# A change to a kernel

A Trainium2 kernel in Tile. Each change is traced through the code before it is run; then its result is given, and at the end why.

## The inputs

From the reference program:

~~~python
D_MODEL = 1024
BATCH = 1
SEQ = 256
DEPTH = 2
GRID_W = 64
CTX_LEN = 256
N_MIXERS = 2
RET_HEADS = 4
RET_QK_DIM = D_MODEL // RET_HEADS
RET_V_DIM = 2 * D_MODEL // RET_HEADS
RET_CHUNK = 128
NAT_HEAD_DIM = 32
NAT_HEADS = D_MODEL // NAT_HEAD_DIM
NAT_WIN_ROWS = 8
NAT_WIN_COLS = 16
MLP_HIDDEN = 4 * D_MODEL
ROPE_BASE = 10000.0
LN_EPS = 1e-5
DN_ALPHA = (2.0 * DEPTH) ** 0.25
DN_BETA = (8.0 * DEPTH) ** -0.25
N_RET_LAYERS = (DEPTH + 1) // 2
N_NAT_LAYERS = DEPTH // 2
PLE_DIM = 256
D_FF = 2752
M_HEADS = 4
M_HEAD_DIM = 256
M_WIDTH = M_HEADS * M_HEAD_DIM
M_CHUNK = 64
CONV_K = 4
A_Q_HEADS = 16
A_KV_HEADS = 4
A_HEAD_DIM = 64
A_GROUP = A_Q_HEADS // A_KV_HEADS
A_WIDTH = A_Q_HEADS * A_HEAD_DIM
A_KV_WIDTH = A_KV_HEADS * A_HEAD_DIM
WINDOW = 128
A_BLOCK = 128
EPS = 1e-6
N_IN = 4 * M_WIDTH + 2 * M_HEADS + A_WIDTH + 2 * A_KV_WIDTH + 2 * D_MODEL
_drawn_inputs = setup_inputs
def setup_inputs(seed=0):
    out = dict(first_inputs(seed))
    for name, value in second_inputs(seed + 1).items():
        if name != "x":
            out[name + "_2"] = value
    return out
def setup_inputs(seed=0):
    import zlib
    import numpy as np
    out = dict(_drawn_inputs(seed))
    spreads = {}
    factors = {'ada_b': 3.061,
     'nat_rpb': 8.0,
     'ffn1_norm_2': 3.969,
     'mix_norm_2': 3.4,
     'm_conv_b_2': 52.312,
     'm_igate_b_2': 200.0,
     'm_out_norm_2': 5.407,
     'a_q_norm_2': 8.0,
     'a_k_norm_2': 8.0,
     'a_sinks_2': 39.318,
     'ffn2_norm_2': 4.056,
     'ple_norm_2': 36.355}
    for name, (base, spread) in spreads.items():
        noise = np.random.default_rng([zlib.crc32(name.encode()), seed]).standard_normal(out[name].shape)
        drawn = base * np.exp(spread * noise) if base else spread * noise
        out[name] = jnp.asarray(drawn.astype(out[name].dtype))
    for name, factor in factors.items():
        out[name] = (out[name] * factor).astype(out[name].dtype)
    return out
~~~

## The kernel

This version passes the check below. Parts that the changes do not touch are left out, as marked.

~~~python
from contextlib import ExitStack
import numpy as np
import concourse.bass as bass
import concourse.tile as tile
from concourse import mybir
F32 = mybir.dt.float32
F32R = mybir.dt.float32r
I32 = mybir.dt.int32
ACTF = mybir.ActivationFunctionType
ALU = mybir.AluOpType
AX = mybir.AxisListType
PSUM = bass.MemoryType.PSUM
P = 128
D = 1024
NK = 8
FF = 2752
NEG = -1.0e30
ALPHA = float(np.float32(4.0 ** 0.25))
RET = {"s8": 12, "s4": 5, "s2": 9, "s1": 2}
NAT = {"hT": 4, "vc": 1, "vw": 2, "st": 2, "u8": 2, "u6": 4, "nb": 3, "s2": 3}
MIX = {"s8": 13, "s4": 1, "s2": 9, "s1": 2}
class Stream:
    def __init__(self, ap):
        self.ap, self.at = ap, 0
    def take(self, n):
        src = self.ap[self.at:self.at + P * n].rearrange("(p e) -> p e", p=P)
        self.at += P * n
        return src
class Kern:
    def __init__(self, ctx, tc, a):
        self.tc, self.nc, self.a = tc, tc.nc, a
        self.fixed = False
        pool = lambda n, **k: ctx.enter_context(tc.tile_pool(name=n, bufs=1, **k))
        self.cp = pool("cp")
        self.wp = pool("wp")
        self.ps = pool("ps", space=PSUM)
        self.dp = pool("dp", space=bass.MemoryType.DRAM)
        self.tin = pool("tin")
        self.phase = ctx.enter_context(ExitStack())
    def const(self, name, shape, src=None, tag=None):
        t = self.cp.tile(shape, F32, tag=tag or "c_" + name, name="c_" + name)
        self.nc.sync.dma_start(out=t, in_=self.a[name] if src is None else src)
        return t
    def S(self, tag, shape, dt=F32, name=None):
        name = name or tag
        return self.sb.tile(shape, dt, tag=tag, name=name, bufs=self.bufs[tag])
    def X(self, name, shape=None):
        return self.cp.tile(shape or [P, D], F32, tag="xc", name=name, bufs=3)
    def space(self, name, bufs):
        self.bufs = bufs
        self.phase.close()
        self.sb = self.phase.enter_context(self.tc.tile_pool(name=name, bufs=1, reuse_waits="tile"))
    def tiny(self, name, w=1, dt=F32, rows=P, bufs=None):
        if bufs:
            return self.tin.tile([rows, w], dt, tag="t_" + name, name="t_" + name, bufs=bufs)
        return self.tin.tile([rows, w], dt, tag="tiny", name="t_" + name, bufs=24)
    def acc(self, shape=None, tag="A"):
        return self.ps.tile(shape or [P, 512], F32, tag="ps" + tag, name="ps" + tag, bufs={"A": 4, "B": 2}[tag])
    def tp(self, shape=None):
        return self.ps.tile(shape or [P, 4, P], F32, tag="tp", name="tp", bufs=2)
    def rows(self, src, n=D, tag="s4"):
        t = self.S(tag, [P, n], name="row")
        self.nc.sync.dma_start(out=t, in_=src.partition_broadcast(P))
        return t
    def copy(self, out, in_, scale=None):
        if scale is None:
            self.nc.scalar.activation(out=out, in_=in_, func=ACTF.Copy)
        else:
            self.nc.scalar.activation(out=out, in_=in_, func=ACTF.Copy, scale=scale)
    def tt(self, out, a, b, op):
        return self.nc.vector.tensor_tensor(out=out, in0=a, in1=b, op=op)
    def ts(self, out, a, s1, op0, s2=None, op1=None):
        if s2 is None:
            self.nc.vector.tensor_scalar(out=out, in0=a, scalar1=s1, scalar2=None, op0=op0)
        else:
            self.nc.vector.tensor_scalar(out=out, in0=a, scalar1=s1, scalar2=s2, op0=op0, op1=op1)
    def stt(self, out, a, s, b, op0, op1):
        self.nc.vector.scalar_tensor_tensor(out=out, in0=a, scalar=s, in1=b, op0=op0, op1=op1)
    def split(self, hi, lo, src):
        self.copy(hi, src)
        return self.tt(lo, src, hi.bitcast(F32), ALU.subtract)
    def piece(self, st, kts, n):
        nc = self.nc
        e = kts * n
        raw = self.wp.tile([P, 2048], F32, tag="raw", name="raw", bufs=2)
        nc.sync.dma_start(out=raw[:, :e], in_=st.take(e))
        parts = []
        nh = 2 if kts > 1 else 1
        h = e // nh
        for i in range(nh):
            hi = self.wp.tile([P, 1024], F32R, tag="hi", name="hi", bufs=5)
            lo = self.wp.tile([P, 1024], F32R, tag="lo", name="lo", bufs=5)
            self.split(hi[:, :h], lo[:, :h], raw[:, i * h:i * h + h])
            parts.append((hi, lo))
        kh = kts // nh
        def get(k):
            hi, lo = parts[k // kh]
            o = (k % kh) * n
            return hi[:, o:o + n], lo[:, o:o + n]
        return get
    def mm(self, out, lhsT, rhs, start=True, stop=True):
        self.pin(self.nc.tensor.matmul(out, lhsT, rhs, start=start, stop=stop))
    def mm3(self, out, sh, sl, mh, ml, start, stop):
        self.mm(out, sh, mh, start, False)
        self.mm(out, sh, ml, False, False)
        self.mm(out, sl, mh, False, stop)
    def transpose(self, out, in_):
        self.pin(self.nc.tensor.transpose(out, in_, self.ident))
    def pin(self, ins):
        if self.fixed:
            self.tc.keep_in_program_order(ins)
    def rsqrt(self, v, nm, w=1, e=None):
        e = e or (self.nc.gpsimd if w == 1 else self.nc.vector)
        j = self.tiny(nm + "j", w, I32)
# ... lines 115 to 130 left out
    def to_T(self, src, xh, xl, tt, ks):
        o = slice(tt * P, tt * P + P)
        for g in range(0, len(ks), 4):
            k = ks[g:g + 4]
            n = len(k)
            ps = self.tp()
            for j in range(n):
                self.nc.tensor.transpose(ps[:, j, :], src[:, (g + j) * P:(g + j) * P + P], self.ident)
            self.split(xh[:, k[0]:k[0] + n, o], xl[:, k[0]:k[0] + n, o], ps[:, :n, :])
# ... lines 140 to 154 left out
    def gemm_tok(self, st, kt, act, kr, done, width=D):
        nn = width // 512
        pd = [[self.acc(tag=g) for _ in range(nn)] for g in "BA"]
        npc = kt // 2
        def run(i, tt, pc):
            o = slice(tt * P, tt * P + P)
            for k in range(2):
                kk = 2 * i + k
                r = kr(kk)
                ah, al = act(kk)
                wh, wl = pc(k)
                for n in range(nn):
                    m = slice(n * 512, n * 512 + 512)
                    self.mm3(pd[tt][n], ah[:r, o], al[:r, o], wh[:r, m], wl[:r, m], kk == 0, kk == kt - 1)
# ... lines 169 to 174 left out
        for tt in range(2):
            for i, pc in last:
                run(i, tt, pc)
            for n in range(nn):
                done(tt, n, pd[tt][n])
    def ws(self, ps, pc, m, w, xh, xl, ts):
        c = slice(m * P, m * P + w)
        for k in range(NK):
            wh, wl = pc(k)
            self.mm3(ps, wh[:, c], wl[:, c], xh[:, k, ts], xl[:, k, ts], k == 0, k == NK - 1)
    def wm(self, ps, pc, n, xh, xl, tt, kts=NK, k0=0, kt=NK):
        o = slice(tt * P, tt * P + P)
        for k in range(kts):
            wh, wl = pc(k)
            self.mm3(ps, xh[:, k0 + k, o], xl[:, k0 + k, o], wh[:, :n], wl[:, :n], k0 + k == 0, k0 + k == kt - 1)
    def new_x(self, name="x"):
        tag = "s8" if "s8" in self.bufs else "u8"
        return tuple(self.S(tag, [P, NK, 256], F32R, name=name + x) for x in "hl")
    def ada_setup(self):
        nc = self.nc
        c = self.const("cT", [P, NK, 2])
        th = self.cp.tile([P, NK, 2], F32, name="c_th")
        self.cst = self.cp.tile([P, NK, 32], F32, name="c_st")
        nc.vector.memset(self.cst, 0.0)
        nc.scalar.activation(out=th, in_=c, func=ACTF.Tanh, scale=0.5)
        self.stt(th, th, 1.0, c, ALU.add, ALU.mult)
        self.ts(self.cst[:, :, 0:2], th, 0.5, ALU.mult)
    def ada_w(self, L, kind, c, tag="s8"):
        n = 4 if tag == "s8" else 2
        w = []
        for k in range(0, NK, n):
            t = self.S(tag, [P, n, 512], name="adaw")
            i = (kind * 2 + c) * 2 + k // 4
            src = self.a["ada_w"][L, i * P * 2048:(i + 1) * P * 2048].rearrange("(p k n) -> p k n", p=P, k=4)
            self.nc.sync.dma_start(out=t, in_=src[:, k % 4:k % 4 + n, :])
            w += [t[:, i, :] for i in range(n)]
        return w
    def ada(self, L, kind, c, out=None, w=None, tag="s4"):
        w = w or self.ada_w(L, kind, c, tag)
        ps = self.acc()
# ... lines 215 to 225 left out
        else:
            o = slice(c * 512, c * 512 + 512)
            b = self.rows(self.a["ada_b"][L, kind * D + c * 512:kind * D + c * 512 + 512], 512, "s2")
            for r in range(2 - L):
                p2 = self.acc(tag="B")
                self.mm(p2, self.selr[:, r, :], s)
                self.tt(out[:, r, o], p2, b, ALU.add)
    def ada_rows(self, L, kind, out, tag="s4"):
        return [lambda c=c: self.ada(L, kind, c, out, tag=tag) for c in range(2)]
    def ada_cols(self, L, kinds):
        return [lambda k=k, c=c: self.ada(L, k, c) for k in kinds for c in range(2)]
    def fill(self, n=1):
        for _ in range(n):
            if self.work:
                self.work.pop(0)()
    def ln_pair(self, L, i, tag="s8"):
        t = self.S(tag, [P, 2, D], name="lnr")
        self.nc.sync.dma_start(out=t[:, 0], in_=self.a["ln_g"][L, i].partition_broadcast(P))
        self.nc.sync.dma_start(out=t[:, 1], in_=self.a["ln_b"][L, i].partition_broadcast(P))
        return t
    def ln(self, t):
# ... lines 247 to 257 left out
        for n in range(2):
            o = slice(n * 512, n * 512 + 512)
            nc.scalar.activation(out=t[:, o], in_=t[:, o], func=ACTF.Identity, scale=r, bias=m)
    def mod_T(self, t, G, B, hh, hl, o):
        nc = self.nc
        for g in range(2):
# ... lines 264 to 274 left out
    def fold(self, lnc, L, i, kind, r):
        g, b = lnc[:, L, i, 0, :], lnc[:, L, i, 1, :]
        mL = self.mod[L if kind else L + 1]
        sh, sc = mL[:, 3 * (kind > 0) + 0, :, r], mL[:, 3 * (kind > 0) + 1, :, r]
        G = self.tiny(f"G{r}", 8, bufs=1)
        B = self.tiny(f"B{r}", 8, bufs=1)
        self.tt(G, g, sc, ALU.mult)
        self.tt(B, b, sc, ALU.mult)
        self.tt(B, B, sh, ALU.add)
        return G, B
    def new_T(self, T, name):
        tag = "s8" if "s8" in self.bufs else "hT"
        return tuple([self.S(tag, [P, 4, T], F32R, name=name + x) for _ in range(2)] for x in "hl")
    def wm4(self, ps, pcs, n, hh, hl, o):
        for k in range(NK):
            wh, wl = pcs[k // 4](k % 4)
            self.mm3(ps, hh[k // 4][:, k % 4, o], hl[k // 4][:, k % 4, o], wh[:, :n], wl[:, :n], k == 0, k == NK - 1)
    def ws4(self, ps, pc, m, hh, hl, o):
        c = slice(m * P, m * P + P)
        for k in range(NK):
            wh, wl = pc(k)
            self.mm3(ps, wh[:, c], wl[:, c], hh[k // 4][:, k % 4, o], hl[k // 4][:, k % 4, o], k == 0, k == NK - 1)
    def decays(self):
        nc, a = self.nc, self.a
        lg = self.cp.tile([P, 8], F32, name="c_lg")
# ... lines 300 to 322 left out
    def retention(self, x_in):
        nc, a = self.nc, self.a
        hh, hl = self.new_T(512, "rT")
# ... lines 326 to 348 left out
        acc = [self.X("acc") for _ in range(2)] + self.res
        def project():
            qk = []
            for i in range(2):
                pc = pre.pop(0) if pre else self.piece(st, NK, 256)
                ab = [self.acc() for _ in range(2)]
                for m in range(2):
                    self.ws4(ab[m], pc, m, hh, hl, slice(0, 512))
                t = self.S("s8", [P, 2, 2, 512], F32R, name="rqk")
                for m in range(2):
                    self.split(t[:, 0, m, 0:256], t[:, 1, m, 0:256], ab[m][:, 0:256])
                A, B = ab[0][:, 256:512], ab[1][:, 256:512]
                v = self.S("s2", [P, 2, 256], name="rot")
                w = self.S("s1", [P, 256], name="rotw")
                self.tt(v[:, 0], A, cs[:, 0], ALU.mult)
                self.tt(w, B, cs[:, 1], ALU.mult)
                self.tt(v[:, 0], v[:, 0], w, ALU.subtract)
                w = self.S("s1", [P, 256], name="rotw")
                self.tt(v[:, 1], B, cs[:, 0], ALU.mult)
                self.tt(w, A, cs[:, 1], ALU.mult)
                self.tt(v[:, 1], v[:, 1], w, ALU.add)
                self.split(t[:, 0, :, 256:512], t[:, 1, :, 256:512], v)
                qk.append(t)
            return qk
        def project_v():
            pcs = [self.piece(st, 4, 512) for _ in range(2)]
            vh = self.S("s8", [P, 4, 512], F32R, name="rvh")
            vl = self.S("s8", [P, 4, 512], F32R, name="rvl")
            for tt in range(4):
                ps = self.acc()
                self.wm4(ps, pcs, 512, hh, hl, slice(tt * P, tt * P + P))
                self.split(vh[:, tt], vl[:, tt], ps)
            return vh, vl
        def scores(q, k, d):
            pt = []
            for kt in range(4):
                lo = 0 if kt < 2 else 256
                n = 512 - lo
                ps = self.acc(tag="B")
                for m in range(2):
                    ko = slice(kt * P, kt * P + P)
                    self.mm3(ps[:, :n], k[:, 0, m, ko], k[:, 1, m, ko], q[:, 0, m, lo:], q[:, 1, m, lo:], m == 0, m == 1)
                val = self.S("s2", [P, 512], name="rpv")
                self.stt(val[:, :n], ps[:, :n], 1.0 / 16, d[:, kt % 2, 0:n], ALU.mult, ALU.mult)
                t = self.S("s4" if kt < 2 else "s2", [P, 2, n], F32R, name="rp")
                self.split(t[:, 0], t[:, 1], val[:, :n])
                pt.append((t, lo))
            return pt
        def project_g():
            pcs = [self.piece(st, 4, 512) for _ in range(2)]
            sg = []
            for tt in range(4):
                ps = self.acc()
                self.wm4(ps, pcs, 512, hh, hl, slice(tt * P, tt * P + P))
                g = self.S("s2", [P, 512], name="sg")
                nc.scalar.activation(out=g, in_=ps, func=ACTF.Tanh, scale=0.5)
                self.stt(g, g, 1.0, ps, ALU.add, ALU.mult)
                sg.append(g)
            return sg
        def values(pt, vh, vl, sg):
            for pair in range(2):
                os_ = []
                mv = self.tiny("rmv", 4)
                for i in range(2):
                    tt = 2 * pair + i
                    ps = self.acc(tag="BA"[pair])
                    kts = range(2) if pair == 0 else range(4)
                    for n, kt in enumerate(kts):
                        t, lo = pt[kt]
                        o = slice(tt * P - lo, tt * P - lo + P)
                        self.mm3(ps, t[:, 0, o], t[:, 1, o], vh[:, kt], vl[:, kt], n == 0, n == len(kts) - 1)
                    bs = self.tiny("rbs", 6)
                    nc.vector.bn_stats(out=bs, in_=ps)
                    nc.vector.bn_aggr(out=mv[:, 2 * i:2 * i + 2], in_=bs)
                    os_.append(ps)
                m2 = mv.rearrange("p (i s) -> p i s", s=2)
                v = self.tiny("rv", 2)
                self.ts(v, m2[:, :, 1], 1e-5, ALU.add)
                r = self.rsqrt(v, "rn", 2)
                self.ts(r, r, 0.5, ALU.mult)
                self.stt(v, m2[:, :, 0], -1.0, r, ALU.mult, ALU.mult)
                for i in range(2):
                    y = self.S("s2", [P, 512], name="ry")
                    nc.scalar.activation(out=y, in_=os_[i], func=ACTF.Identity, scale=r[:, i:i + 1], bias=v[:, i:i + 1])
                    self.tt(sg[2 * pair + i], y, sg[2 * pair + i], ALU.mult)
        qk = project()
        decay = self.decays()
        dec = [decay(0)]
        self.work = self.ada_cols(0, (3, 4))
        for h in range(4):
# ... lines 439 to 442 left out
            if h < 3:
                self.fill()
            pt = scores(*qk, dec[h // 2][:, h % 2])
            sg = project_g()
            if h == 0:
                dec.append(decay(1))
            if h < 3:
                self.fill()
            values(pt, vh, vl, sg)
            if h < 3:
                qk = project()
            else:
                g2 = self.S("s8", [P, 2, D], name="grow")
                self.work += self.ada_rows(0, 5, g2)
# ... lines 457 to 461 left out
            pcs = [self.piece(so, 4, 512) for _ in range(2)]
            order = [(tt, n) for n in range(2) for tt in range(4)] if h < 3 else [(tt, n) for tt in range(4) for n in range(2)]
            for tt, n in order:
                ps = self.acc()
                o = slice(tt * P, tt * P + P)
                c = slice(n * 512, n * 512 + 512)
                for k in range(4):
                    wh, wl = pcs[n](k)
                    self.mm3(ps, yh[:, k, o], yl[:, k, o], wh, wl, k == 0, k == 3)
                if h == 0:
                    self.copy(acc[tt][:, c], ps)
                elif h < 3:
                    self.tt(acc[tt][:, c], acc[tt][:, c], ps, ALU.add)
                else:
                    t = self.S("s2", [P, 512], name="yt")
                    self.tt(t, ps, g1[:, int(tt < 2), c], ALU.mult)
                    self.tt(acc[tt][:, c], acc[tt][:, c], t, ALU.add)
            if h == 2:
                for tt in range(4):
                    for n in range(2):
                        c = slice(n * 512, n * 512 + 512)
                        xt = self.S("s2", [P, 512], name="xt")
                        nc.sync.dma_start(out=xt, in_=x_in[tt][:, c])
                        self.tt(acc[tt][:, c], acc[tt][:, c], g1[:, int(tt < 2), c], ALU.mult)
                        self.stt(acc[tt][:, c], xt, ALPHA, acc[tt][:, c], ALU.mult, ALU.add)
        return acc, g2
    def res_rows(self, t, pair):
        self.stt(t, t, ALPHA, pair[:, 0], ALU.mult, ALU.mult)
        self.tt(t, t, pair[:, 1], ALU.add)
    def scaled_bias(self, pair):
        self.copy(pair[:, 1], pair[:, 1], ALPHA)
    def mlp0(self, acc, hh, hl, g2):
        nc, a = self.nc, self.a
        s1, s2 = Stream(a["mlp1_0"]), Stream(a["mlp2_0"])
        for qt in range(4):
            fh, fl = self.new_T(512, "f")
            for j in range(4):
                pc = self.piece(s1, NK, 256)
                for m in range(2):
                    ps = self.acc()
                    self.ws4(ps, pc, m, hh, hl, slice(0, 512))
                    k = 2 * j + m
                    r = self.S("s2", [P, 512], name="relu")
                    nc.scalar.activation(out=r, in_=ps, func=ACTF.Relu)
                    self.tt(r, r, r, ALU.mult)
                    self.split(fh[k // 4][:, k % 4, :], fl[k // 4][:, k % 4, :], r)
                if j in (0, 2, 3):
                    self.fill()
            for n in range(2):
                c = slice(n * 512, n * 512 + 512)
                pcs = [self.piece(s2, 4, 512) for _ in range(2)]
                for tt in range(4):
                    ps = self.acc()
                    self.wm4(ps, pcs, 512, fh, fl, slice(tt * P, tt * P + P))
                    t = self.S("s2", [P, 512], name="yt")
                    self.tt(t, ps, g2[:, int(tt < 2), c], ALU.mult)
                    self.tt(acc[tt][:, c], acc[tt][:, c], t, ALU.add)
    def nat(self, acc, hh, hl, g1):
        nc, a = self.nc, self.a
        st = Stream(a["nat_in"])
        vc = self.S("vc", [P, 2, D], name="nvc")
        vn = self.S("u8", [P, 2, D], name="nvl")
        vw = [self.S("vw", [80, 2, D], name="nvw") for _ in range(2)]
        for n in range(2):
            pcs = [self.piece(st, 4, 512) for _ in range(2)]
            c = slice(n * 512, n * 512 + 512)
            for tt in range(4):
                ps = self.acc()
                self.wm4(ps, pcs, 512, hh, hl, slice(tt * P, tt * P + P))
                self.copy((vc if tt < 2 else vn)[:, tt % 2, c], ps)
        for b in range(2):
            for i in range(2):
                nc.sync.dma_start(out=vw[b][40 * i:40 * i + 40, :, :], in_=vn[64 * i + 24 * b:64 * i + 24 * b + 40, :, :])
        self.zero = self.cp.tile([P, 256], F32, tag="k2", name="zero")
        nc.vector.memset(self.zero, 0.0)
        oh, ol = self.new_x("no")
        sc32 = float(np.float32(32 ** -0.5))
        pieces, x, bounces, stacks, pos, units, pts = {}, {}, {}, {}, {}, {}, {}
        def load(m):
            pieces[m] = self.piece(st, NK, 256)
        def project_q(m):
            x[m] = [self.wp.tile([P, 1024], F32R, tag=t, name="nx", bufs=5) for t in ("hi", "lo")]
            x0, x1 = (t[:, 0:832] for t in x[m])
            pq = self.acc([P, 256], "B")
            self.ws4(pq, pieces[m], 0, hh, hl, slice(256, 512))
            q4 = pq.rearrange("p (r b c) -> p b r c", b=2, c=32)
            qo = lambda t: t[:, 576:832].rearrange("p (b r c) -> p b r c", b=2, c=32)
            for b in range(2):
                nc.scalar.activation(out=qo(x1)[:, b], in_=q4[:, b], func=ACTF.Copy, scale=sc32)
                self.stt(qo(x0)[:, b], q4[:, b], sc32, qo(x1)[:, b].bitcast(F32), ALU.mult, ALU.subtract)
        def project_k(m, half):
            x0, x1 = (t[:, 0:832] for t in x[m])
            if half == 0:
                pk = self.acc([P, 256], "B")
                self.ws4(pk, pieces[m], 1, hh, hl, slice(0, 256))
                self.split(x0[:, 160:416], x1[:, 160:416], pk)
                return
            pk = self.acc([P, 256], "B")
            self.ws4(pk, pieces.pop(m), 1, hh, hl, slice(256, 512))
            pk3 = pk.rearrange("p (r c) -> p r c", c=64)
            w3 = lambda t, b: t[:, 416 * b:416 * b + 160].rearrange("p (r c) -> p r c", c=40)
            for b in range(2):
                self.split(w3(x0, b), w3(x1, b), pk3[:, :, 24 * b:24 * b + 40])
            bounce = self.dp.tile([2, P, 832], F32, tag="bounce", name="bounce", bufs=3)
            for i, t in enumerate(x.pop(m)):
                nc.sync.dma_start(out=bounce[i], in_=t[:, 0:832].bitcast(F32))
            bounces[m] = bounce
        def stack(m):
            src = bounces.pop(m).rearrange("x (h d) n -> x d h n", d=32)
            stacks[m] = self.S("st", [96, 4, 832], F32R, name="nst")
            sf = stacks[m].bitcast(F32)
            nc.sync.dma_start(out=sf[0:32, :, 0:576], in_=src[0, :, :, 0:576])
            nc.sync.dma_start(out=sf[0:32, :, 576:832], in_=src[1, :, :, 576:832])
            nc.sync.dma_start(out=sf[32:64], in_=src[0])
            nc.sync.dma_start(out=sf[64:96], in_=src[1])
        def scores(m, h2):
            mx, rs = self.tiny("nmx", 8), self.tiny("nrs", 4)
            nb = self.S("nb", [P, 4, 160], name="nb")
            nc.sync.dma_start(out=nb, in_=a["nat_bias"][2 * m + h2])
            s4 = self.S("u6", [P, 4, 416], name="nsc")
            sc = [s4[:, i, :] for i in range(4)]
            for i in range(4):
                hd, b = 2 * h2 + i // 2, i % 2
                s = stacks[m][:, hd, :]
                ps = self.acc([P, 416])
                self.mm(ps, s[:, 576 + P * b:576 + P * b + P], s[:, 160 * b:160 * b + 416])
                loc, far = (slice(0, 160), slice(160, 416)) if b == 0 else (slice(256, 416), slice(0, 256))
                for j, (o, t) in enumerate(((loc, nb[:, i, :]), (far, self.zero))):
                    nc.vector.tensor_tensor_reduce(out=sc[i][:, o], in0=ps[:, o], in1=t, scale=1.0, scalar=NEG, op0=ALU.add, op1=ALU.max, accum_out=mx[:, 4 * j + i:4 * j + i + 1])
            nm = self.tiny("nnm", 4)
            self.tt(nm, mx[:, 0:4], mx[:, 4:8], ALU.max)
            self.ts(nm, nm, -1.0, ALU.mult)
            for i in range(4):
                nc.scalar.activation(out=sc[i], in_=sc[i], func=ACTF.Exp, bias=nm[:, i:i + 1], accum_out=rs[:, i:i + 1])
            r = self.tiny("nr", 4)
            nc.vector.reciprocal(out=r, in_=rs)
            for i in range(4):
                self.ts(sc[i], sc[i], r[:, i:i + 1], ALU.mult)
            units[m, h2] = sc
        def turn(m, h2, hd):
            sc = units[m, h2]
            pl = self.tp([80, 4, P])
            pc_ = self.tp([P, 4, P])
            for b in range(2):
                s = sc[2 * hd + b]
                lo, co = (0, 160) if b == 0 else (256, 0)
                for j in range(2):
                    self.transpose(pl[:, 2 * b + j, :], s[:, lo + 80 * j:lo + 80 * j + 80])
                    self.transpose(pc_[:, 2 * j + b, :], s[:, co + P * j:co + P * j + P])
            t = self.X("npt", [P, 2, 4, P])
            self.copy(t[:80, 0], pl)
            self.copy(t[:, 1], pc_)
            pts[hd] = t
        def values(m, h2):
            del units[m, h2]
            if h2 == 0:
                pos[m] = self.acc([P, 256])
            po = pos[m]
            for j in range(2):
                for hd in range(2):
                    g = 32 * (2 * h2 + hd)
                    c = slice(P * m + g, P * m + g + 32)
                    self.mm(po[g:g + 32, :], vc[:, j, c], pts[hd][:, 1, 2 * j:2 * j + 2, :].rearrange("p b q -> p (b q)"), j == 0, False)
            for b in range(2):
                for j in range(2):
                    for hd in range(2):
                        g = 32 * (2 * h2 + hd)
                        c = slice(P * m + g, P * m + g + 32)
                        self.mm(po[g:g + 32, P * b:P * b + P], vw[b][:, j, c], pts[hd][:80, 0, 2 * b + j, :], False, b + j == 2)
            if h2 == 1:
                p4 = po.rearrange("p (b r c) -> p b r c", b=2, c=32)
                o4 = lambda t: t[:, m, :].rearrange("p (r b c) -> p b r c", b=2, c=32)
                for b in range(2):
                    self.split(o4(oh)[:, b], o4(ol)[:, b], p4[:, b])
        self.fixed = True
        for m in range(4):
            load(m)
            if m == 3:
                break
            project_q(m)
            project_k(m, 0)
            project_k(m, 1)
            if m < 2:
                stack(m)
        scores(0, 0)
        scores(0, 1)
        for m in range(8):
            more = m + 3 < 8
            for h2 in range(2):
                if m < 7:
                    scores(m + 1, h2)
                turn(m, h2, 0)
                if more:
                    (project_q if h2 == 0 else lambda i: project_k(i, 0))(m + 3)
                turn(m, h2, 1)
                if more and h2:
                    project_k(m + 3, 1)
                if h2 and m + 4 < 8:
                    load(m + 4)
                if h2 == 0 and m < 6:
                    stack(m + 2)
                values(m, h2)
        self.fixed = False
        def done(tt, n, ps):
            c = slice(n * 512, n * 512 + 512)
            t = self.S("s2", [P, 512], name="yt")
            self.tt(t, ps, g1[:, c], ALU.mult)
            self.tt(acc[tt][:, c], acc[tt][:, c], t, ALU.add)
        self.gemm_tok(Stream(a["nat_o"]), NK, lambda k: (oh[:, k], ol[:, k]), lambda k: P, done)
    def mlp1(self, acc, xh, xl, g2):
        nc, a = self.nc, self.a
        s1 = Stream(a["mlp1_1"])
        hid = [self.new_x("f1") for _ in range(4)]
        for j in range(16):
            pc = self.piece(s1, NK, 256)
            fh, fl = hid[j // 4]
            k0 = 2 * j % 8
            if j == 0:
                for tt in range(2):
                    ps = self.acc([P, 256])
                    o = slice(tt * P, tt * P + P)
                    for k in range(NK):
                        wh, wl = pc(k)
                        self.mm3(ps, xh[k // 4][:, k % 4, o], xl[k // 4][:, k % 4, o], wh, wl, k == 0, k == NK - 1)
                    r = self.S("s1", [P, 256], name="relu1")
                    nc.scalar.activation(out=r, in_=ps, func=ACTF.Relu)
                    self.tt(r, r, r, ALU.mult)
                    self.to_T(r, fh, fl, tt, [0, 1])
                continue
            ps = self.acc([P, 2, 256])
            for m in range(2):
                self.ws4(ps[:, m, :], pc, m, xh, xl, slice(0, 256))
            r = self.S("s2", [P, 2, 256], name="relu")
            nc.scalar.activation(out=r, in_=ps, func=ACTF.Relu)
            self.tt(r, r, r, ALU.mult)
            self.split(fh[:, k0:k0 + 2, :], fl[:, k0:k0 + 2, :], r)
        def done(tt, n, ps):
            c = slice(n * 512, n * 512 + 512)
            t = self.S("s2", [P, 512], name="yt")
            self.tt(t, ps, g2[:, 0, c], ALU.mult)
            self.tt(acc[tt][:, c], acc[tt][:, c], t, ALU.add)
        self.gemm_tok(Stream(a["mlp2_1"]), 32, lambda k: (hid[k // 8][0][:, k % 8], hid[k // 8][1][:, k % 8]), lambda k: P, done)
    def first(self):
        nc, a = self.nc, self.a
        self.space("l0", RET)
        self.ada_setup()
        self.mod = [self.cp.tile([P, 6, NK, 2], F32, name=f"c_mod{i}") for i in range(2)]
        self.res = [self.cp.tile([P, D], F32, name=f"res{i}") for i in range(2)]
        x_in = [a["ctx"][0:P], a["ctx"][P:256], a["x"][0:P], a["x"][P:256]]
        acc, g2 = self.retention(x_in)
        lnc = self.lnc
        hh, hl = self.new_T(512, "mT")
        pair = self.ln_pair(0, 0)
        self.scaled_bias(pair)
        GB = [self.fold(lnc, 0, 0, 1, r) for r in range(2)]
        for tt in range(4):
            self.ln(acc[tt])
            self.mod_T(acc[tt], *GB[int(tt < 2)], hh, hl, slice(tt * P, tt * P + P))
        for tt in range(4):
            self.res_rows(acc[tt], pair)
        g1 = self.X("g1")
        self.work += self.ada_cols(1, (0, 1, 3, 4)) + self.ada_rows(1, 2, g1.rearrange("p (r n) -> p r n", r=1))
        self.mlp0(acc, hh, hl, g2)
        self.fill(len(self.work))
        self.space("l1", NAT)
        hh, hl = self.new_T(512, "nT")
        pair = self.ln_pair(0, 1, "u8")
        self.scaled_bias(pair)
        GB = [self.fold(lnc, 0, 1, 0, r) for r in range(2)]
        for tt in range(4):
            self.ln(acc[tt])
            self.mod_T(acc[tt], *GB[int(tt < 2)], hh, hl, slice(tt * P, tt * P + P))
        acc = acc[2:]
        for t in acc:
            self.res_rows(t, pair)
        self.nat(acc, hh, hl, g1)
        self.space("l2", MIX)
        x = self.new_x("pT")
        hh, hl = ([t[:, 0:4, :], t[:, 4:8, :]] for t in x)
        pair = self.ln_pair(1, 0)
        self.scaled_bias(pair)
        G, B = self.fold(lnc, 1, 0, 1, 0)
        for tt in range(2):
            self.ln(acc[tt])
            self.mod_T(acc[tt], G, B, hh, hl, slice(tt * P, tt * P + P))
        g2 = self.S("s8", [P, 1, D], name="grow")
        self.work = self.ada_rows(1, 5, g2, "s8")
        self.fill(2)
        for t in acc:
            self.res_rows(t, pair)
        self.mlp1(acc, hh, hl, g2)
        self.pj = self.ple_proj(0)
        pair = self.ln_pair(1, 1)
# ... lines 755 to 761 left out
    def ffn(self, h, norm, wgu, wd):
# ... lines 763 to 769 left out
        def act(k):
            th, tl = hid[k // 8]
            return th[:, k % 8, :], tl[:, k % 8, :]
        for j in range(11):
            n = min(256, FF - j * 256)
            hh, hl = hid[j // 4]
            k0 = (2 * j) % 8
            pg = self.piece(st, NK, n)
            if j == 0:
# ... lines 779 to 785 left out
                for tt in range(2):
                    th = self.S("s2", [P, 256], name="th")
                    nc.scalar.activation(out=th, in_=gs[tt], func=ACTF.Tanh, scale=0.5)
                    self.stt(th, th, 1.0, gs[tt], ALU.add, ALU.mult)
                    gu = self.S("s2", [P, 256], name="gu")
                    self.tt(gu, th, us[tt], ALU.mult)
                    self.to_T(gu, hh, hl, tt, [0, 1])
                continue
            ms = [(0, P)] + [(1, n - P)]
# ... lines 795 to 802 left out
            gu = self.S("s2", [P, 2, 256], name="gu")
            whole = [(P, slice(0, 2))] if n == 256 else [(P, slice(0, 1)), (n - P, slice(1, 2))]
            for w, m in whole:
                nc.scalar.activation(out=th[:w, m], in_=g[:w, m], func=ACTF.Tanh, scale=0.5)
                self.stt(th[:w, m], th[:w, m], 1.0, g[:w, m], ALU.add, ALU.mult)
                self.tt(gu[:w, m], th[:w, m], u[:w, m], ALU.mult)
                km = slice(k0 + m.start, k0 + m.stop)
                self.split(hh[:w, km, :], hl[:w, km, :], gu[:w, m])
        def done(tt, n, ps):
            o = slice(n * 512, n * 512 + 512)
            self.stt(h[tt][:, o], ps, 0.25, h[tt][:, o], ALU.mult, ALU.add)
        self.gemm_tok(sd, 22, act, lambda k: P if k < 21 else 64, done)
    def mix(self, h, L):
# ... lines 816 to 822 left out
        conv = self.sb.tile([P, 16, 5], F32, tag="conv", name="conv", bufs=1)
# ... lines 824 to 849 left out
        gh = self.sb.tile([P, NK, 8], F32R, tag="gh", name="gh", bufs=1)
        gl = self.sb.tile([P, NK, 8], F32R, tag="gl", name="gl", bufs=1)
# ... lines 852 to 886 left out
        uT = self.sb.tile([P, 2, 4], F32, tag="uT", name="uT", bufs=1)
        em = self.sb.tile([P, 2, 4], F32, tag="em", name="em", bufs=1)
# ... lines 889 to 920 left out
        mv = self.sb.tile([P, 2, 4, 257], F32, tag="mv", name="mv", bufs=1)
# ... lines 922 to 924 left out
        units = {}
        def scores(p, n):
            nb = n + 1
            mx = self.tiny("mx", 8)
            sc = {}
            for g in range(4):
                pair = self.S("s2", [P, 2, 256], name="sc")
                for s in range(2):
                    ps = self.acc([P, 256], "B")
                    o = slice(64 * s, 64 * s + 64)
                    self.mm(ps[:, :nb * P], aqT[o, 4 * p + g, sl(n, P)], akT[o, p, 0:nb * P])
                    t = pair[:, s, :]
                    i = 2 * g + s
                    nc.vector.tensor_tensor_reduce(out=t[:, :nb * P], in0=ps[:, :nb * P], in1=mask[:, 256 - nb * P:256], scale=1.0, scalar=NEG, op0=ALU.add, op1=ALU.max, accum_out=mx[:, i:i + 1])
                    sc[g, s] = t
            sk = sink[:, 8 * p:8 * p + 8]
            self.tt(mx, mx, sk, ALU.max)
            nm = self.tiny("nm", 8)
            self.ts(nm, mx, -1.0, ALU.mult)
            den = self.tiny("den", 8)
            for (g, s), t in sc.items():
                i = 2 * g + s
                nc.scalar.activation(out=t[:, :nb * P], in_=t[:, :nb * P], func=ACTF.Exp, bias=nm[:, i:i + 1], accum_out=den[:, i:i + 1])
            es = self.tiny("es", 8)
            self.tt(es, sk, nm, ALU.add)
            nc.scalar.activation(out=es, in_=es, func=ACTF.Exp)
            self.tt(den, den, es, ALU.add)
            r = self.tiny("rden", 8)
            nc.vector.reciprocal(out=r, in_=den)
            for (g, s), t in sc.items():
                i = 2 * g + s
                self.ts(t[:, :nb * P], t[:, :nb * P], r[:, i:i + 1], ALU.mult)
            units[p, n] = sc
        def values(p, n):
            nb = n + 1
            sc = units.pop((p, n))
            pts = {}
            for kb in range(nb):
                for s in range(2):
                    ps = self.tp()
                    for g in range(4):
                        nc.tensor.transpose(ps[:, g, :], sc[g, s][:, sl(kb, P)], self.ident)
                    pt = self.S("s2", [P, 512], name="apt")
                    self.copy(pt, ps.rearrange("p g q -> p (g q)"))
                    pts[kb, s] = pt
            ops = self.acc()
            for kb in range(nb):
                for s in range(2):
                    self.mm(ops[64 * s:64 * s + 64, :], av[:, kb, sl(2 * p + s, 64)], pts[kb, s], kb == 0, kb == nb - 1)
            o3 = ops.rearrange("p (g q) -> p g q", g=4)
            self.split(ha[:, sl(p, 4), sl(n, P)], hal[:, sl(p, 4), sl(n, P)], o3)
# ... lines 976 to 980 left out
        def gate(dst, j):
            pc = self.piece(st, NK, 256)
            for tt in range(2):
                ps = self.acc([P, 256])
                self.wm(ps, pc, 256, xh, xl, tt)
                nc.scalar.activation(out=dst[:, tt, sl(j, 256)], in_=ps, func=ACTF.Tanh, scale=0.5)
        def value(j):
            pc = self.piece(st, NK, 256)
            for tt in range(2):
                ps = self.acc([P, 256])
                self.wm(ps, pc, 256, xh, xl, tt)
                self.copy(mv[:, tt, j, 0:256], ps)
# ... lines 993 to 1045 left out
        def done_a(tt, n, ps):
            o = sl(n, 512)
            self.stt(mg[tt][:, o], thg[1][:, tt, o], 1.0, ps, ALU.add, ALU.mult)
        self.gemm_tok(Stream(a["w_a"][L]), NK, lambda k: (ha[:, k], hal[:, k]), lambda k: P, done_a)
        mT, mTl = self.new_x("mT")
        def done_m(tt, n, ps):
            o = sl(n, 512)
            t = self.S("s2", [P, 512], name="mm")
            self.stt(t, thg[0][:, tt, o], 1.0, ps, ALU.add, ALU.mult)
            self.tt(mg[tt][:, o], t, mg[tt][:, o], ALU.add)
            self.to_T(mg[tt][:, o], mT, mTl, tt, list(range(4 * n, 4 * n + 4)))
        self.gemm_tok(Stream(a["w_m"][L]), NK, lambda k: (hm[:, k], hml[:, k]), lambda k: P, done_m)
        def done(tt, n, ps):
            o = sl(n, 512)
            self.stt(h[tt][:, o], ps, 0.5, h[tt][:, o], ALU.mult, ALU.add)
        self.gemm_tok(Stream(a["w_out"][L]), NK, lambda k: (mT[:, k], mTl[:, k]), lambda k: P, done)
    def vcopy(self, out, in_):
        self.nc.vector.tensor_copy(out=out, in_=in_)
    def ple_proj(self, L):
        a = self.a
        pr = self.S("s2", [P, 2, 256], name="pr")
        self.nc.sync.dma_start(out=pr, in_=a["pT"][L])
        pq = self.S("s4", [P, 2, 2, 256], F32R, name="pq")
        self.split(pq[:, 0], pq[:, 1], pr)
        pj = self.S("s8", [P, 2, D], name="pj")
        def keep(tt, n, ps):
            self.copy(pj[:, tt, n * 512:n * 512 + 512], ps)
        self.gemm_tok(Stream(a["ple_proj"][L]), 2, lambda k: (pq[:, 0, k], pq[:, 1, k]), lambda k: P, keep)
        return pj
# ... lines 1075 to 1080 left out
        def done(tt, n, ps):
            o = slice(n * 512, n * 512 + 512)
            th = self.S("s2", [P, 512], name="pth")
            nc.scalar.activation(out=th, in_=ps, func=ACTF.Tanh, scale=0.5)
            self.stt(th, th, 1.0, pj[:, tt, o], ALU.add, ALU.mult)
            self.stt(h[tt][:, o], th, 0.5, h[tt][:, o], ALU.mult, ALU.add)
        self.gemm_tok(Stream(a["ple_gate"][L]), NK, lambda k: (xh[:, k], xl[:, k]), lambda k: P, done)
    def second(self, h):
        a = self.a
        self.swa_mask = self.const("swa_mask", [P, 256], tag="k1")
        self.tri = self.const("tri", [P, P])
        self.sel4 = self.const("sel4", [4, 4, P], tag="k2")
        for L in range(2):
            self.ffn(h, a["ffn1_norm"][L], a["ffn1_gu"][L], a["ffn1_d"][L])
            self.mix(h, L)
            self.ffn(h, a["ffn2_norm"][L], a["ffn2_gu"][L], a["ffn2_d"][L])
            self.ple(h, L, self.pj)
            if L == 0:
                self.pj = self.ple_proj(1)
    def run(self, out):
        h = self.first()
        self.second(h)
        for tt in range(2):
            self.nc.sync.dma_start(out=out[tt * P:tt * P + P], in_=h[tt])
def _pc(w, k0, kts, cols):
    return w[k0 * P:(k0 + kts) * P, cols].reshape(kts, P, -1).transpose(1, 0, 2).reshape(-1)
def _cat(parts):
    return np.concatenate([np.ascontiguousarray(x).reshape(-1) for x in parts])
def _down(w, kts=2):
    k = w.shape[0]
    if k % P:
        w = np.concatenate([w, np.zeros((P - k % P, w.shape[1]), w.dtype)])
    return _cat([_pc(w, i, kts, slice(None)) for i in range(0, w.shape[0] // P, kts)])
def _gu(g, u):
    out = []
    for c in range(0, FF, 256):
        s = slice(c, min(FF, c + 256))
        out += [_pc(g, 0, NK, s), _pc(u, 0, NK, s)]
    return _cat(out)
def _colsets(w, cols, n=256):
    return [_pc(w, 0, NK, cols[i:i + n]) for i in range(0, len(cols), n)]
def _both(w, a, b):
    return [y for z in zip(_colsets(w, a), _colsets(w, b)) for y in z]
def layout_second(x):
    f = {}
    L = 2
# ... lines 1127 to 1146 left out
    f["a_gain"] = np.stack([np.stack([np.tile(x["a_q_norm_2"][i], 2), np.tile(x["a_k_norm_2"][i], 2)], 1) for i in range(L)])
# ... lines 1148 to 1215 left out
_OUT = ((1, 256, 1024), "float32")
def kernel(**inputs):
# ... lines 1218 to 1225 left out
    a = {k: nc.dram_tensor(f"in_{k}_dram", v.shape, mybir.dt.from_np(v.dtype), kind="ExternalInput").ap() for k, v in f.items()}
    out = nc.dram_tensor("out_0_dram", (256, D), F32, kind="ExternalOutput").ap()
# ... lines 1228 to 1233 left out
~~~

## The check

Each version is built for the chip and then run in the instruction-level simulator with its race detector on. The run must end, and the outputs must be finite and agree with the reference within bounds. A version can fail by a data race, a semaphore race, a deadlock, NaN or inf, wrong values, a read of memory that it has not written, or a refusal by the build. The simulator fills memory that was never written with NaN and refuses most reads of bytes that still belong to an earlier tile. Tile gives a tile its slot at its first write; tiles of one tag take their slots in the order in which the code first writes them, while other ready work may be reordered; a deadlock over slots is found when the kernel is built.

## Change 1, to the kernel above

~~~diff
--- before.py
+++ after.py
@@ -536,36 +536,38 @@
         nc.vector.memset(self.zero, 0.0)
         oh, ol = self.new_x("no")
         sc32 = float(np.float32(32 ** -0.5))
-        pieces, x, bounces, stacks, pos, units, pts = {}, {}, {}, {}, {}, {}, {}
+        pieces, bounces, stacks, pos, units, pts = {}, {}, {}, {}, {}, {}
         def load(m):
             pieces[m] = self.piece(st, NK, 256)
-        def project_q(m):
-            x[m] = [self.wp.tile([P, 1024], F32R, tag=t, name="nx", bufs=5) for t in ("hi", "lo")]
-            x0, x1 = (t[:, 0:832] for t in x[m])
-            pq = self.acc([P, 256], "B")
-            self.ws4(pq, pieces[m], 0, hh, hl, slice(256, 512))
-            q4 = pq.rearrange("p (r b c) -> p b r c", b=2, c=32)
+        def project(m):
+            pc = pieces.pop(m)
+            x = [self.wp.tile([P, 1024], F32R, tag=t, name="nx", bufs=5) for t in ("hi", "lo")]
+            x0, x1 = (t[:, 0:832] for t in x)
+            q4 = lambda t: t.rearrange("p (r b c) -> p b r c", b=2, c=32)
             qo = lambda t: t[:, 576:832].rearrange("p (b r c) -> p b r c", b=2, c=32)
-            for b in range(2):
-                nc.scalar.activation(out=qo(x1)[:, b], in_=q4[:, b], func=ACTF.Copy, scale=sc32)
-                self.stt(qo(x0)[:, b], q4[:, b], sc32, qo(x1)[:, b].bitcast(F32), ALU.mult, ALU.subtract)
-        def project_k(m, half):
-            x0, x1 = (t[:, 0:832] for t in x[m])
-            if half == 0:
-                pk = self.acc([P, 256], "B")
-                self.ws4(pk, pieces[m], 1, hh, hl, slice(0, 256))
-                self.split(x0[:, 160:416], x1[:, 160:416], pk)
-                return
-            pk = self.acc([P, 256], "B")
-            self.ws4(pk, pieces.pop(m), 1, hh, hl, slice(256, 512))
-            pk3 = pk.rearrange("p (r c) -> p r c", c=64)
+            k3 = lambda t: t.rearrange("p (r c) -> p r c", c=64)
             w3 = lambda t, b: t[:, 416 * b:416 * b + 160].rearrange("p (r c) -> p r c", c=40)
-            for b in range(2):
-                self.split(w3(x0, b), w3(x1, b), pk3[:, :, 24 * b:24 * b + 40])
-            bounce = self.dp.tile([2, P, 832], F32, tag="bounce", name="bounce", bufs=3)
-            for i, t in enumerate(x.pop(m)):
-                nc.sync.dma_start(out=bounce[i], in_=t[:, 0:832].bitcast(F32))
-            bounces[m] = bounce
+            for i, o in enumerate((slice(256, 512), slice(0, 256), slice(256, 512))):
+                ps = self.acc([P, 256], "B")
+                for k in range(NK):
+                    c = slice(P * (i > 0), P * (i > 0) + P)
+                    wh, wl = pc(k)
+                    self.mm3(ps, wh[:, c], wl[:, c], hh[k // 4][:, k % 4, o], hl[k // 4][:, k % 4, o], k == 0, k == NK - 1)
+                    if k == 3:
+                        yield
+                if i == 0:
+                    for b in range(2):
+                        nc.scalar.activation(out=qo(x1)[:, b], in_=q4(ps)[:, b], func=ACTF.Copy, scale=sc32)
+                        self.stt(qo(x0)[:, b], q4(ps)[:, b], sc32, qo(x1)[:, b].bitcast(F32), ALU.mult, ALU.subtract)
+                elif i == 1:
+                    self.split(x0[:, 160:416], x1[:, 160:416], ps)
+                else:
+                    for b in range(2):
+                        self.split(w3(x0, b), w3(x1, b), k3(ps)[:, :, 24 * b:24 * b + 40])
+                    bounces[m] = self.dp.tile([2, P, 832], F32, tag="bounce", name="bounce", bufs=3)
+                    for j, t in enumerate((x0, x1)):
+                        nc.sync.dma_start(out=bounces[m][j], in_=t.bitcast(F32))
+                yield
         def stack(m):
             src = bounces.pop(m).rearrange("x (h d) n -> x d h n", d=32)
             stacks[m] = self.S("st", [96, 4, 832], F32R, name="nst")
@@ -579,7 +581,7 @@
             nb = self.S("nb", [P, 4, 160], name="nb")
             nc.sync.dma_start(out=nb, in_=a["nat_bias"][2 * m + h2])
             s4 = self.S("u6", [P, 4, 416], name="nsc")
-            sc = [s4[:, i, :] for i in range(4)]
+            sc = units[m, h2] = [s4[:, i, :] for i in range(4)]
             for i in range(4):
                 hd, b = 2 * h2 + i // 2, i % 2
                 s = stacks[m][:, hd, :]
@@ -588,6 +590,8 @@
                 loc, far = (slice(0, 160), slice(160, 416)) if b == 0 else (slice(256, 416), slice(0, 256))
                 for j, (o, t) in enumerate(((loc, nb[:, i, :]), (far, self.zero))):
                     nc.vector.tensor_tensor_reduce(out=sc[i][:, o], in0=ps[:, o], in1=t, scale=1.0, scalar=NEG, op0=ALU.add, op1=ALU.max, accum_out=mx[:, 4 * j + i:4 * j + i + 1])
+                if i == 1:
+                    yield
             nm = self.tiny("nnm", 4)
             self.tt(nm, mx[:, 0:4], mx[:, 4:8], ALU.max)
             self.ts(nm, nm, -1.0, ALU.mult)
@@ -597,7 +601,7 @@
             nc.vector.reciprocal(out=r, in_=rs)
             for i in range(4):
                 self.ts(sc[i], sc[i], r[:, i:i + 1], ALU.mult)
-            units[m, h2] = sc
+            yield
         def turn(m, h2, hd):
             sc = units[m, h2]
             pl = self.tp([80, 4, P])
@@ -633,34 +637,35 @@
                 o4 = lambda t: t[:, m, :].rearrange("p (r b c) -> p b r c", b=2, c=32)
                 for b in range(2):
                     self.split(o4(oh)[:, b], o4(ol)[:, b], p4[:, b])
+        def step(*gens):
+            for g in gens:
+                next(g, None)
         self.fixed = True
-        for m in range(4):
+        for m in range(3):
             load(m)
-            if m == 3:
-                break
-            project_q(m)
-            project_k(m, 0)
-            project_k(m, 1)
+        for m in range(3):
+            for _ in project(m):
+                pass
+            load(m + 3)
             if m < 2:
                 stack(m)
-        scores(0, 0)
-        scores(0, 1)
+        for h2 in range(2):
+            for _ in scores(0, h2):
+                pass
         for m in range(8):
-            more = m + 3 < 8
+            p = project(m + 3) if m < 5 else iter(())
             for h2 in range(2):
-                if m < 7:
-                    scores(m + 1, h2)
+                sc = scores(m + 1, h2) if m < 7 else iter(())
                 turn(m, h2, 0)
-                if more:
-                    (project_q if h2 == 0 else lambda i: project_k(i, 0))(m + 3)
+                step(p)
                 turn(m, h2, 1)
-                if more and h2:
-                    project_k(m + 3, 1)
-                if h2 and m + 4 < 8:
-                    load(m + 4)
+                step(sc, p, sc, p)
+                values(m, h2)
                 if h2 == 0 and m < 6:
                     stack(m + 2)
-                values(m, h2)
+            step(p, p)
+            if m + 6 < 8:
+                load(m + 6)
         self.fixed = False
         def done(tt, n, ps):
             c = slice(n * 512, n * 512 + 512)
~~~

### Trace

1. Hunks in the diff's order.
 - First hunk: the dictionary `x` goes. `project_q` and `project_k` become one generator `project(m)` that yields six times. It pops `pieces[m]` at its first step, takes `x` from tags `hi` and `lo` (bufs=5 each), three `psB` tiles (bufs=2), and one `bounce` tile (bufs=3).
 - Second hunk: `units[m, h2]` is set at the start of `scores`.
 - Third and fourth hunks: `scores` becomes a generator that yields after i == 1 and at its end.
 - Fifth hunk: adds `step`. The prologue now calls `load(0)`, `load(1)`, `load(2)` first, then for m = 0..2 `project(m)`, `load(m + 3)`, and `stack(m)` while m < 2. The main loop interleaves the steps, and its loads run at `m + 6`.

2. Does the generator complete in time? Each of the three groups yields at k == 3 and after its evacuation, so there are six yields. One main-loop trip runs, per h2, `step(p)` once and `step(sc, p, sc, p)`, which advances p twice. Two passes make six advances. The sixth runs through the bounce DMAs, and the trailing `step(p, p)` only exhausts the generator. `sc` gets two advances per pass, and its second ends after the normalising `self.ts`. The scores of m + 1 are thus complete before trip m + 1 turns them. Closed by the yield counts.

3. Are the names there when read? `stack(m + 2)` in trip m pops `bounces[m + 2]`. For m = 0 that is `bounces[2]`, set by the prologue's `project(2)`. For m = 1 it is `bounces[3]`, set in trip 0. The last is m = 5, with `bounces[7]` from trip 4. `pieces`: the prologue loads 0..5 and trips 0 and 1 load 6 and 7. `project(7)` starts in trip 4. The stream is taken in order 0..7. `del units[m, h2]` in `values` follows both turns. `project(m)` in the prologue is drained by `for _ in`. All names close.

4. Are the slices equivalent? In the new loop i = 0 uses weight columns 0:128 with tokens 256:512, i = 1 columns 128:256 with tokens 0:256, and i = 2 columns 128:256 with tokens 256:512. Those match the removed `ws4` calls with m = 0, 1, 1. The destinations 576:832, 160:416 and the two 160-wide windows at 0 and 416 cover 0:832 whole, so the DMA `in_=t.bitcast(F32)` of x0 and x1 reads only written bytes. Values close.

5. What do interleaved accumulation groups do in PSUM? A project group paused at k == 3 sits in a `psB` tile while scores write `psA` tiles and turns write `tp` tiles. Each tile is padded to its own bank. The Trainium skill says a `first_mm` clears bits only in its own bank over the quadrants written, so an open group in another bank keeps its bits. The total is 4 + 2 + 2 = 8 banks. Closed for values.

6. Slots of `st` and `u6`. `st` has 2: `stack(2)` in trip 0 comes after both scores of m = 0 were issued, and slot 0's readers are those. `u6` has 4: at most (m,0), (m,1), (m+1,0), (m+1,1) live; `units` (m+2,0) is first written after `values(m, 0)` and also after `values(m, 1)`. Closed.

7. Now `hi` and `lo`. `piece(st, NK, 256)` has kts = 8, so nh = 2 and h = 1024: two `hi` tiles and two `lo` tiles per load. With the removed prologue the order was p0a, p0b, x0, p1a, p1b, x1, and so on. While piece m and x[m] were held, 3 tiles lived, and the next load made 5, which is the constant `bufs=5`. In the new prologue the `hi` order of first writes is p0a, p0b, p1a, p1b, p2a, p2b, x0, p3a, p3b. The first five take all five slots. The sixth, p2b, needs one of them free.

8. Who can free a slot for p2b? Before `project(2)` nothing frees p2a, and p1a and p1b are read only by `project(1)`. So p0a or p0b must go. Both are read in every one of the three groups of `project(0)`: `wh, wl = pc(k)` with k = 0..3 from p0a and k = 4..7 from p0b. The last readers are the matmuls of group i = 2.

9. Could group i = 2 run before p2b is written? Its output is the third `self.acc([P, 256], "B")`, and `psB` has two slots. Group 0 takes one, group 1 the other. Group 2's first matmul needs the release of group 0's or group 1's tile. Group 0's tile is released after `nc.scalar.activation(out=qo(x1)[:, b], ...)` and the `self.stt(qo(x0)[:, b], ...)` that read it. Group 1's tile is released after `self.split(x0[:, 160:416], x1[:, 160:416], ps)`.

10. Can those evacuations run? They write x0 (`hi`) and x1 (`lo`), whose slots come at their first writes. x0 stands after p2b in the `hi` order, and x1 after p2b's `lo` tile in the `lo` order, since tiles of one tag are first written in code order. Even apart from that order, all five `hi` slots and all five `lo` slots hold p0a..p2a, so no slot is left for either.

11. The ring: p2b's `self.split` waits for p0a or p0b to be released; that waits for group i = 2; that waits for a `psB` slot; that waits for the writes into x1 and x0; those wait for slots behind p2b. Does reordering break it? Groups 0 and 1 can run, and the `raw` tile (bufs=2) is only a staging tile whose DMA can finish. The matmuls are held in program order by `pin`, but no order of other ready work supplies a sixth slot or a third `psB` bank. Earlier `hi` users, the `nat_in` value pieces, end with their matmuls and free all five slots, so at best exactly five are free.

12. Remaining places. The steady state holds the same excess: after `load(m + 3)` three pieces are wanted, six tiles, plus x. The `psA` tile kept in `pos[m]` leaves three for scores, each drained by the VectorE reduces. Each `bounce` tile is last read by its `stack`. None of these precedes the ring. The left-out lines of `mod_T` and `ada` run before this and do not change the tag sizes printed in `piece` and `acc`.

13. Weighing: values, names, yield counts and PSUM groups hold. The fault is that three loads ahead want six tiles of `hi` and of `lo` against five, and the two `psB` slots keep `project(0)` from finishing its reads. It holds on every schedule and lies in slot allocation, so the forecast is a deadlock found when the kernel is built.

Verdict before the run: it deadlocks (chance of passing: 3 in 100).

### Result

The version deadlocked.

~~~text
DeadlockException: Deadlock detected!
Tile c_swa_mask_10716 (needed by I-10717, InstDMACopy from kernel.py::42) is waiting for a slot of tag 'k1' of pool 'cp' (bufs=1); all of that tag's slots are held by c_selr_258.
Tile t_gbias_20050 (needed by I-20051, InstDMACopy from kernel.py::831) is waiting for a slot of tag 't_gbias' (without tag= or offset=, a tile's tag is its name) of pool 'tin' (bufs=1); all of that tag's slots are held by t_gbias_12683.
Tile t_again_20052 (needed by I-20053, InstDMACopy from kernel.py::833) is waiting for a slot of tag 't_again' (without tag= or offset=, a tile's tag is its name) of pool 'tin' (bufs=1); all of that tag's slots are held by t_again_12685.
Tile t_sink_20054 (needed by I-20055, InstDMACopy from kernel.py::835) is waiting for a slot of tag 't_sink' (without tag= or offset=, a tile's tag is its name) of pool 'tin' (bufs=1); all of that tag's slots are held by t_sink_12687.
Tile c_sel4_10720 (needed by I-10721, InstDMACopy from kernel.py::42) is waiting for a slot of tag 'k2' of pool 'cp' (bufs=1); all of that tag's slots are held by zero_6649.
Tile nb_7225 (needed by I-7226, InstDMACopy from kernel.py::582) is waiting for a slot of tag 'nb' (without tag= or offset=, a tile's tag is its name) of pool 'l1' (bufs=3); all of that tag's slots are held by nb_6995, nb_7029, nb_7104.
Tile hi_6679 (needed by I-6681, InstActivation from kernel.py::67) is waiting for a slot of tag 'hi' (without tag= or offset=, a tile's tag is its name) of pool 'wp' (bufs=5); all of that tag's slots are held by hi_6655, hi_6659, hi_6665, hi_6669, hi_6675.
Tile psB_6741 (needed by I-6742, InstMatmult from kernel.py::102) is waiting for a slot of tag 'psB' (without tag= or offset=, a tile's tag is its name) of pool 'ps' (bufs=2); all of that tag's slots are held by psB_6685, psB_6714.
[cut]
~~~

## Trying a fix

Steps 7 to 11 found this: `hi_6679` is the sixth piece tile behind `hi_6655` to `hi_6675`, and `psB_6741` is group 2 of `project(0)` behind `psB_6685` and `psB_6714`. Loads must run two pieces ahead, not three: four tiles plus x fill five slots.

~~~diff
--- before.py
+++ after.py
@@ -642,10 +642,10 @@
                 next(g, None)
         self.fixed = True
-        for m in range(3):
+        for m in range(2):
             load(m)
         for m in range(3):
             for _ in project(m):
                 pass
-            load(m + 3)
+            load(m + 2)
             if m < 2:
                 stack(m)
@@ -665,6 +665,6 @@
                     stack(m + 2)
             step(p, p)
-            if m + 6 < 8:
-                load(m + 6)
+            if m + 5 < 8:
+                load(m + 5)
         self.fixed = False
         def done(tt, n, ps):
~~~

At each x, two pieces hold four slots of `hi` and of `lo`, and x takes the fifth once the previous x has gone to its bounce. Each next load follows the last read of the piece it replaces. The prologue loads 0 to 4, trips 0 to 2 load 5 to 7, and `project(7)` starts in trip 4. No tile size changes. The remaining risk is a fault in the new interleaving that the deadlock hid; the other slot counts close in code order, so a pass is likely. Chance of passing: 80 in 100.

The patched version passed the check.

The run confirms that the patched version builds and passes the check; it was not run on a chip. The patch cures the fault for the check and gives up the third piece loaded ahead, while still loading one piece earlier than the kernel above. "Loads must run two pieces ahead" is too strong: x in another tag would also break the ring. "At each x, two pieces" fails for `project(7)`, where only piece 7 is left.

## Why change 1 failed

Rule, from the stated Tile behaviour: tiles of one tag are first written in code order, so a load queued ahead of an x in `hi` and `lo` must find its slots without waiting, even indirectly, for that x to be written. In the kernel above, each later `load` came after the projection before it, so a piece, its x and the next piece made exactly five.

On a chip. The build stops while the instructions are being ordered, so no program exists and nothing reaches a chip.

The trace in hindsight. The forecast was right, by the right cause. Steps 7 to 11 decided it, and they hold. The message shows two waits of the ring, for `hi` and for `psB`; the wait of x0 and x1 is read from the code, and the `lo` wait is not printed. Step 13's summary leaves out x, which step 11 has: six tiles against five alone would only make the sixth wait for `project(0)`. The pass of the patched version settles, for the simulator, the doubts on names, yields, `st`, `u6`, `bounce` and paused PSUM groups. No verdict rested on left-out lines.

To carry over. When loads are hoisted ahead of their consumer, list the first writes per tag in code order and check whether the consumer's own output tile shares that tag behind a load that waits for the consumer to finish, counting the PSUM slots it needs to get there.
